# A change to a kernel

A Trainium2 kernel in Tile. Each change is traced through the code before it is run; then its result is given, and at the end why.

## The inputs

From the reference program:

~~~python
D_MODEL = 1024
BATCH = 1
SEQ = 512
DEPTH = 2
DEC_BATCH = 8
DEC_SEQ = 8
PAST_LEN = 4096
PAGE_SIZE = 128
N_MIXERS = 2
EXPAND = 2
D_INNER = EXPAND * D_MODEL
HEAD_DIM = 64
N_HEADS = D_INNER // HEAD_DIM
W_LORA = 96
A_LORA = 96
V_LORA = 64
POOL_WINDOWS = (2, 4, 8, 16)
N_POOL_GROUPS = len(POOL_WINDOWS)
POOL_GROUP = D_INNER // N_POOL_GROUPS
POOL_BUF = max(POOL_WINDOWS) - 1
N_RWKV = (DEPTH + 1) // 2
N_POOL = DEPTH // 2
NORM_EPS = 1e-6
GN_EPS = 64e-5
kernel_name = 'rwkv7_pool_hybrid_step'
_drawn_inputs = setup_inputs
def setup_inputs(seed: int = 0) -> dict:
    key = jax.random.key(seed)
    ks = iter(jax.random.split(key, 64))
    f32 = jnp.float32
    def nrm(shape, s):
        return jax.random.normal(next(ks), shape, f32) * s
    def uni(shape, lo, hi):
        return jax.random.uniform(next(ks), shape, f32, lo, hi)
    D, C, NR, NP = D_MODEL, D_INNER, N_RWKV, N_POOL
    NV = max(NR - 1, 0)
    return {
        'x_prompt': nrm((BATCH, SEQ, D), 1.0),
        'x_sample': nrm((DEC_BATCH, DEC_SEQ, D), 1.0),
        'state_shift': nrm((NR, DEC_BATCH, D), 1.0),
        'state_wkv': nrm((NR, DEC_BATCH, N_HEADS, HEAD_DIM, HEAD_DIM), 0.5),
        'state_pool': nrm((NP, DEC_BATCH, POOL_BUF, C), 1.0),
        'rwkv_norm': 1.0 + nrm((NR, D), 0.05),
        'rwkv_mu': uni((NR, 6, D), 0.0, 1.0),
        'rwkv_w_r': nrm((NR, D, C), D ** -0.5),
        'rwkv_w_k': nrm((NR, D, C), D ** -0.5),
        'rwkv_w_v': nrm((NR, D, C), D ** -0.5),
        'rwkv_w_z': nrm((NR, D, C), D ** -0.5),
        'rwkv_w0': uni((NR, C), -6.0, -1.0),
        'rwkv_w1': nrm((NR, D, W_LORA), D ** -0.5),
        'rwkv_w2': nrm((NR, W_LORA, C), 0.3 * W_LORA ** -0.5),
        'rwkv_a0': nrm((NR, C), 0.1),
        'rwkv_a1': nrm((NR, D, A_LORA), D ** -0.5),
        'rwkv_a2': nrm((NR, A_LORA, C), 0.5 * A_LORA ** -0.5),
        'rwkv_v0': nrm((NV, C), 0.1),
        'rwkv_v1': nrm((NV, D, V_LORA), D ** -0.5),
        'rwkv_v2': nrm((NV, V_LORA, C), 0.5 * V_LORA ** -0.5),
        'rwkv_k_k': 0.85 + nrm((NR, C), 0.05),
        'rwkv_k_a': 1.0 + nrm((NR, C), 0.05),
        'rwkv_r_k': nrm((NR, N_HEADS, HEAD_DIM), 0.1),
        'rwkv_gn_g': 1.0 + nrm((NR, C), 0.05),
        'rwkv_gn_b': nrm((NR, C), 0.02),
        'rwkv_w_o': nrm((NR, C, D), C ** -0.5),
        'pool_norm': 1.0 + nrm((NP, D), 0.05),
        'pool_w_in': nrm((NP, D, 2 * C), D ** -0.5),
        'pool_w_grp': nrm((NP, N_POOL_GROUPS, POOL_GROUP, POOL_GROUP), POOL_GROUP ** -0.5),
        'pool_b_grp': nrm((NP, N_POOL_GROUPS, POOL_GROUP), 0.02),
        'pool_scale': 1.0 + nrm((NP, C), 0.1),
        'pool_w_o': nrm((NP, C, D), C ** -0.5),
        'final_norm': 1.0 + nrm((D,), 0.05),
    }
def setup_inputs(seed=0):
    import zlib
    import numpy as np
    out = dict(_drawn_inputs(seed))
    spreads = {}
    factors = {'rwkv_w1': 4.3, 'rwkv_w2': 4.225, 'rwkv_gn_b': 6.145, 'pool_b_grp': 5.791}
    for name, (base, spread) in spreads.items():
        noise = np.random.default_rng([zlib.crc32(name.encode()), seed]).standard_normal(out[name].shape)
        drawn = base * np.exp(spread * noise) if base else spread * noise
        out[name] = __import__('jax').numpy.asarray(drawn.astype(out[name].dtype))
    for name, factor in factors.items():
        out[name] = (out[name] * factor).astype(out[name].dtype)
    return out
~~~

## The kernel

This version passes the check below. Parts that the changes do not touch are left out, as marked.

~~~python
import numpy as np
import concourse.bass as bass
import concourse.tile as tile
from concourse import mybir
F32 = mybir.dt.float32
F32R = mybir.dt.float32r
I32 = mybir.dt.int32
AF = mybir.ActivationFunctionType
ALU = mybir.AluOpType
PSUM = bass.MemoryType.PSUM
DRAM = bass.MemoryType.DRAM
ET = mybir.EngineType
AX = mybir.AxisListType.X
T = 576
TP = 512
HT = 288
KD = 8
KC = 16
# ... lines 19 to 154 left out
        "618.4 574.7 325.4 381.7 652.8 847.5 "
    ),
}
# ... lines 158 to 163 stand in the diff
    def __getitem__(self, k):
        return self.get()[k]
class Plan:
    ENG = ["PE", "ACT", "DVE", "POOL", "SP", "NIL"]
    LAT = {"PE": {"PE": 0, "ACT": 197, "DVE": 196, "POOL": 224, "SP": 0}, "ACT": {"PE": 230, "ACT": 38, "DVE": 131, "POOL": 159, "SP": 0},
           "DVE": {"PE": 202, "ACT": 128, "DVE": 127, "POOL": 155, "SP": 0}, "POOL": {"PE": 150, "ACT": 75, "DVE": 75, "POOL": 102, "SP": 0},
# ... lines 170 to 173 left out
        self.bufs, self.ops, self.users = {}, [], {}
# ... lines 175 to 177 left out
    def op(self, eng, dur, fn, need=(), use=(), due=0.0, dense=0, work=(0.0, 0.0)):
# ... lines 179 to 181 left out
        if dense in (1, 2):
            work = (dur - 6.0, work[1] or 864.0)
        self.ops.append((eng, float(dur), fn, sorted(set(need)), list(use), float(due), dense, work, label, self.ctx[1]))
        return i
    def order(self):
        ops, bufs = self.ops, self.bufs
        due = [o[5] for o in ops]
# ... lines 189 to 203 left out
        tick, work, warm = 0, 0.0, True
        cand = {e: [] for e in self.ENG}
        taken = {b: [] for b in bufs}
# ... lines 207 to 212 left out
        while any(cand.values()):
            best = None
            for e in self.ENG:
                lo, pick = 1e17, []
                for i in cand[e]:
# ... lines 218 to 226 stand in the diff
                        pick.append((t, i))
                        lo = min(lo, t)
                if not pick:
                    continue
                d = share + RATE * (lo - free[e]) > -1
                t, i = min(((t, i) for t, i in pick if t <= lo),
                           key=lambda x: (ops[x[1]][6] < 3, (ops[x[1]][6] > 0) != d if e == "PE" else 0, due[x[1]], x[1]))
# ... lines 234 to 243 left out
            if e == "PE":
                k = int(t // self.TICK)
                if k != tick:
                    warm = k == tick + 1 and work >= self.WARM
                    tick, work = k, 0.0
# ... lines 249 to 281 left out
def body(tc, nc, a):
    V, S, G, PE, SP = nc.vector, nc.scalar, nc.gpsimd, nc.tensor, nc.sync
    stack = []
    def pool(name, bufs=1, space=None):
# ... lines 286 to 301 left out
    ident, bones, ones = C("ident"), C("bones"), C("ones")
# ... lines 303 to 309 left out
      SP.dma_start(out=cst, in_=a["cst"][:, :CO["xinit"][0]])
      SP.dma_start(out=par, in_=a["par"])
      V.tensor_scalar(out=dcols(0), in0=pcols("w0"), scalar1=0.5, scalar2=None, op0=ALU.mult)
      V.tensor_scalar(out=dcols(1), in0=pcols("a0"), scalar1=0.5, scalar2=None, op0=ALU.mult)
      V.tensor_scalar(out=dcols(2), in0=pcols("kk"), scalar1=0.5, scalar2=None, op0=ALU.mult)
      V.tensor_scalar(out=dcols(3), in0=pcols("kk"), scalar1=-1.0, scalar2=None, op0=ALU.mult)
      V.tensor_scalar(out=dcols(4), in0=pcols("ka"), scalar1=0.5, scalar2=None, op0=ALU.mult)
      V.tensor_scalar(out=dcols(5), in0=pcols("ka"), scalar1=-0.5, scalar2=1.0, op0=ALU.mult, op1=ALU.add)
      V.tensor_tensor(out=dcols(6), in0=pcols("bgrp"), in1=pcols("scale"), op=ALU.mult)
# ... lines 319 to 322 left out
    def split(src, hi, lo, hi_eng=None, lo_eng=None):
        (hi_eng or S).copy(out=hi, in_=src) if (hi_eng or S) is S else hi_eng.tensor_copy(hi, src)
        (lo_eng or V).tensor_tensor(out=lo, in0=src, in1=hi.bitcast(F32), op=ALU.subtract)
    def load_w(src, lo_eng=None, nm="w", pool=None):
        wf = wp.tile([128, 8, 128], F32, tag="wf", name="wf_" + nm)
        SP.dma_start(out=wf, in_=src)
# ... lines 329 to 333 left out
        PE.matmul(out, wh, xh, start=first, stop=False)
        PE.matmul(out, wh, xl, start=False, stop=False)
        PE.matmul(out, wl, xh, start=False, stop=last)
# ... lines 337 to 349 left out
        V.tensor_scalar(out=x, in0=x, scalar1=mul, scalar2=eps, op0=ALU.mult, op1=ALU.add)
        V.tensor_scalar(out=t.bitcast(I32), in0=x.bitcast(I32), scalar1=1, scalar2=None, op0=ALU.logical_shift_right)
        V.tensor_tensor(out=y.bitcast(I32), in0=magic[:, :9], in1=t.bitcast(I32), op=ALU.subtract)
# ... lines 353 to 360 left out
    a_d = [dp.tile([128, T], F32, name=f"a_d{i}") for i in range(KC)]
    p_d = [dp.tile([128, T], F32, name=f"p_d{i}") for i in range(KC)]
    r_d = [dp.tile([128, T], F32, name=f"r_d{i}") for i in range(KC)]
# ... lines 364 to 369 left out
        def op(eng, dur, fn, need=(), use=(), due=0.0, dense=0, work=(0.0, 0.0)):
# ... lines 371 to 373 left out
        def buf(n, *i):
            w = T if n in BUFT and n not in ("sg", "L") else None
            return bf(n, *i)[:, :w] if w else bf(n, *i)
        def dma(dur, out, in_, need=(), use=(), due=0.0):
            def f():
                SP.dma_start(out=out(), in_=in_())
# ... lines 380 to 387 left out
            def f(k=k):
                S.activation(buf("mx", "sq", k), xn[k], AF.Square)
            e = op("ACT", 573, f, [lx[k]], [("mx", "sq", k)], -100)
            for h in range(2):
                def f(k=k, h=h):
                    PE.matmul(buf("s", "ssq", h)[:, :HT], ones, hs(buf("mx", "sq", k), h), start=k == 0, stop=k == KD - 1)
                mms.append(op("PE", 480, f, [e] + mms[-2:-1], [("mx", "sq", k), ("s", "ssq", h)], -100, 2, (0, 1152)))
        rse, urs = [], ("L", "rs")
        rs = lambda: buf(*urs)[:, :T]
        for h in range(2):
            def f(h=h):
                S.activation(hs(rs(), h), buf("s", "ssq", h)[:, :HT], AF.Sqrt, bias=eps_c, scale=1.0 / 1024.0)
            e = op("ACT", 384, f, mms, [("s", "ssq", h), urs], -100)
            def f(h=h):
                V.reciprocal(hs(rs(), h), hs(rs(), h))
# ... lines 403 to 408 left out
            def f(k=k):
                V.scalar_tensor_tensor(out=xn[k], in0=xn[k], scalar=P_("norm", k), in1=rs(), op0=ALU.mult, op1=ALU.mult)
            e = op("DVE", 729, f, rse + mms[2 * k:2 * k + 2], [urs], d)
            E, eng, cc = (V, "DVE", 0.55) if k in DXV else (G, "POOL", 1.0)
            def f(k=k, E=E):
                E.tensor_tensor(out=dx[k][:, 1:TP], in0=xn[k][:, 0:TP - 1], in1=xn[k][:, 1:TP], op=ALU.subtract)
# ... lines 415 to 427 left out
        def mix(i, k, hi, lo, need, use, due, lo_eng, tag="mx"):
            um = (tag, i, k)
            def f():
                V.scalar_tensor_tensor(out=buf(*um), in0=dx[k], scalar=P_("mu", 8 * i + k), in1=xn[k], op0=ALU.mult, op1=ALU.add)
# ... lines 432 to 434 left out
            def f():
                S.copy(out=hi(), in_=buf(*um))
            e = op("ACT", 573, f, [e], [um] + use, due + .5)
            def f():
                (V if lo_eng == "DVE" else G).tensor_tensor(out=lo(), in0=buf(*um), in1=hi().bitcast(F32), op=ALU.subtract)
# ... lines 440 to 442 left out
        def proj(key, inst, ws, wk, xs, xe, tag, nm, due, rows=128):
# ... lines 444 to 458 left out
        for i, nm, wk, oh, ol, due in ((1, "w1", "WZ", th_h, th_l, -60.0), (4, "a1", "WO", xa_h, xa_l, -60.0 + 2)):
# ... lines 460 to 465 left out
                def f(h=h, nm=nm):
                    S.activation(hs(buf("td", nm)[:96], h), buf("s", nm, h)[:96, :HT], AF.Tanh if nm == "w1" else AF.Copy)
                e.append(op("ACT", 291, f, mm, [("td", nm), ("s", nm, h)], due + 9))
            def f(oh=oh, nm=nm):
                S.copy(out=oh, in_=buf("td", nm)[:96])
            x = op("ACT", 573, f, e, [("td", nm)], due + 9)
            def f(oh=oh, ol=ol, nm=nm):
                V.tensor_tensor(out=ol, in0=buf("td", nm)[:96], in1=oh.bitcast(F32), op=ALU.subtract)
# ... lines 474 to 492 left out
                def f(m=m, h=h):
                    S.copy(out=hs(buf("ks", m), h), in_=buf("kv", "k", m, h)[:, :HT])
                ke.append(op("ACT", 291, f, [kmm[h]], [uks, ("kv", "k", m, h)], dk + 6))
            def f(m=m):
                S.activation(buf("kq", m), buf("ks", m), AF.Square, scale=P_("kk", m))
# ... lines 498 to 503 left out
                def f(m=m, h=h):
                    S.copy(out=hs(buf("vs", m), h), in_=buf("kv", "v", m, h)[:, :HT])
                ve.append(op("ACT", 291, f, [vmm[h]], [uvs, ("kv", "v", m, h)], d0 + 6))
            dma(819, lambda m=m: v_d[m], lambda m=m: buf("vs", m), ve, [uvs], d0 + 12)
            def f(m=m):
                V.transpose(buf("vt", m).rearrange("p b c i -> p c b i"), buf("vs", m).rearrange("p (c b j) -> p c b j", b=2, j=32))
# ... lines 510 to 514 left out
            def f(m=m):
                S.copy(out=buf("lh", m), in_=buf("lf", m))
            e = op("ACT", 307, f, [ld], [ulf, ulh], d0 - 4)
            def f(m=m):
                G.tensor_tensor(out=buf("ll", m), in0=buf("lf", m), in1=buf("lh", m).bitcast(F32), op=ALU.subtract)
# ... lines 520 to 530 left out
                    def f(h=h, ps=ps, ut=ut, bias=bias):
                        S.activation(hs(buf(*ut), h), buf(*ps)[:, :HT], AF.Tanh, bias=bias, scale=0.5)
# ... lines 533 to 536 left out
                def f(m=m, h=h, ps=ps):
                    PE.matmul(buf(*ps)[:, :HT], bones, hs(buf("kq", m), h), start=True, stop=True)
                e = op("PE", 480, f, [kqe], [ukq, ps], d0 + 4, 2, (0, 1152))
                smm.append(e)
                def f(m=m, h=h, ps=ps):
                    V.tensor_scalar(out=hs(buf("kq", m), h), in0=buf(*ps)[:, :HT], scalar1=1e-24, scalar2=None, op0=ALU.max)
                e2.append(op("DVE", 365, f, [e], [ukq, ps], d0 + 5))
            def f(m=m):
                V.reciprocal(buf("kq", m), buf("kq", m))
            e = op("DVE", 3669, f, e2, [ukq], d0 + 8)
            def f(m=m):
                V.scalar_tensor_tensor(out=buf("kq", m), in0=buf("ks", m), scalar=D_(2, m), in1=buf("kq", m), op0=ALU.mult, op1=ALU.mult)
# ... lines 549 to 555 left out
            def f(m=m):
                V.tensor_tensor_scan(out=buf("L", m), data0=scan, data1=buf("sg", m), initial=0.0, op0=ALU.mult, op1=ALU.add)
# ... lines 558 to 566 left out
            def f(m=m):
                S.activation(buf("kh", m), buf("ta", m), AF.Identity, bias=D_(5, m), scale=D_(4, m))
            e = op("ACT", 760, f, pre["a1"], [uta, ukh], d0 + 4)
            def f(m=m):
                G.tensor_tensor(out=buf("kh", m), in0=buf("ks", m), in1=buf("kh", m), op=ALU.mult)
            khe = op("POOL", 1360, f, [e] + ke, [uks, ukh], d0 + 5)
            dma(819, lambda m=m: kh_d[m], lambda m=m: buf("kh", m), [khe], [ukh], d0 + 16)
            def f(m=m):
                V.scalar_tensor_tensor(out=buf("ta", m), in0=buf("ta", m), scalar=1.0, in1=buf("kq", m), op0=ALU.add, op1=ALU.mult)
            tae = op("DVE", 669, f, [rec, e], [uta, ukq], d0 + 10)
            def f(m=m):
                V.scalar_tensor_tensor(out=buf("Pp", m), in0=buf("ks", m), scalar=D_(3, m), in1=buf("Pp", m), op0=ALU.mult, op1=ALU.mult)
# ... lines 579 to 582 left out
                def f(m=m, j=j, u=u):
                    V.tensor_tensor(out=buf("BK", m)[:, :, j, :], in0=c9(buf(*u)), in1=c9(buf("Pi", m)), op=ALU.mult)
# ... lines 585 to 595 left out
                def f(m=m, k=k):
                    V.transpose(buf("BT", m)[:, k].rearrange("p b i c -> p c b i"), buf("BS", m)[:, k].rearrange("p (c b j) -> p c b j", b=2, j=32))
# ... lines 598 to 612 left out
                def f(m=m, h=h):
                    S.activation(hs(buf("ks", "z", m), h), buf("kv", "z", m, h)[:, :HT], AF.Silu)
# ... lines 615 to 621 left out
    pa = pool("pa", 1)
# ... lines 623 to 638 left out
    WZ, WO = (tuple([wf] + [wlp.tile([128, 8, 128], F32R, name=f"w{x}_{n}") for x in "hl"]) for n in "zo")
    SETS = {"WZ": WZ, "WO": WO}
    WBUF = {**{s + x: (0, 1) for s in SETS for x in "01"}, "Wf": (0, 1)}
    def buffers(BUF, sb, ps, f32r=lambda n, i: False):
# ... lines 643 to 653 left out
    def weights(op, src, key, inst, due, need=(), lo="DVE", nc_=128):
        wf, wh, wl = (t[:, :, :nc_] for t in SETS[key])
        def f():
            SP.dma_start(out=wf, in_=src)
# ... lines 658 to 661 left out
            def f(sl=sl):
                S.copy(out=wh[:, sl], in_=wf[:, sl])
            e = op("ACT", 520, f, need=[ld], use=[("Wf", key, *inst), (key + str(j), *inst)], due=due)
            def f(sl=sl):
                (V if lo == "DVE" else G).tensor_tensor(out=wl[:, sl], in0=wf[:, sl], in1=wh[:, sl].bitcast(F32), op=ALU.subtract)
            out.append([op(lo, 602 if lo == "DVE" else 1200, f, need=[e], use=[("Wf", key, *inst), (key + str(j), *inst)], due=due + 1)])
        return out
    TT = [128, EXT]
    BUFT = ("ks", "kq", "vs", "td", "Pc", "Pp", "Pi", "ta", "kh", "mx")
    BUF = {**{n: (TT, b) for n, b in (("ks", 2), ("kq", 2), ("vs", 1), ("td", 1), ("sg", 1), ("L", 1), ("Pc", 2), ("Pp", 1),
# ... lines 672 to 676 left out
    plan = Plan()
    plan.nc = nc
# ... lines 679 to 683 left out
    TIb = []
    tail = {}
    def swap_psum():
        psA_cm.__exit__(None, None, None)
        tail["psL"] = tc.tile_pool(name="psL", bufs=1, space=PSUM)
        tail["ps"] = tail["psL"].__enter__()
    def swap_sbuf():
        close()
# ... lines 692 to 714 stand in the diff
           "TI": (0, NTI), "rd": (0, 3), **WBUF}
    LATE, _o = {}, 0
    for n, shape in (("ACC", [KD, T]), ("um", [2, 8, 64]), ("SS", [8, 64]), ("yc", [9, 64]), ("sq", [9, 64]), ("v", [T]), ("zl", [T]), ("zs", [T])):
# ... lines 718 to 728 left out
    def buf(n, *i):
        return late(n) if n in LATE else buf_l(n, *i)
    def v2(t):
        return t.rearrange("p (h i) -> p h i", h=2)
    plan.bufs.update({**{n: b for n, (_, b) in BUF.items()}, **{n: 1 for n in LATE}})
    def op(eng, dur, fn, need=(), use=(), **kw):
        need = list(need)
# ... lines 736 to 746 left out
    by = {}
    rlast = []
    def rproj(m):
        plan.at("r", m)
        due = 7.0 * m + P0 - 40
# ... lines 752 to 764 left out
        for dst, src, u in ((rt, p_d, uP), (kh, kh_d, uK), (vs, v_d, uV)):
            def f(dst=dst, src=src):
                SP.dma_start(out=dst(), in_=src[m])
            ld.append(op("SP", 819, f, use=[u], due=due))
        e1, e4 = [], []
        for h in range(2):
            pk, bk = ("oo", "r", m, h), ("oo", "b", m, h)
            mms = []
            for k in range(KD):
# ... lines 774 to 777 left out
                mms.append(op("PE", 367, f, need=ws[k // 4] + [xre[k]] + mms[-1:], use=[pk, (f"{wn}{k // 4}", "r", m)], due=due + .1 * (8 * h + k),
                              dense=2))
            rlast.append(mms[-1])
            def f(h=h, pk=pk):
                V.tensor_tensor(out=hs(rt(), h), in0=buf(*pk)[:, :HT], in1=hs(rt(), h), op=ALU.mult)
            e1.append(op("DVE", 369, f, need=mms + ld[:1], use=[pk, uP], due=due + 4))
            def f(h=h, pk=pk):
                V.scalar_tensor_tensor(out=hs(kh(), h), in0=buf(*pk)[:, :HT], scalar=P_("rk", m), in1=hs(kh(), h), op0=ALU.mult,
                                       op1=ALU.mult)
            e = op("DVE", 369, f, need=mms + ld[1:2], use=[pk, uK], due=due + 4)
            def f(h=h, bk=bk):
                PE.matmul(buf(*bk)[:, :HT], bones, hs(kh(), h), start=True, stop=True)
            e = op("PE", 490, f, need=[e], use=[bk, uK], due=due + 5, dense=2, work=(0, 1152))
            def f(h=h, bk=bk):
                V.tensor_tensor(out=hs(vs(), h), in0=buf(*bk)[:, :HT], in1=hs(vs(), h), op=ALU.mult)
            e = op("DVE", 369, f, need=[e, ld[2]], use=[bk, uV], due=due + 6)
            def f(h=h):
                S.activation(hs(vs(), h), hs(vs(), h), AF.Identity, bias=P_("gnb", m))
            e4.append(op("ACT", 427, f, need=[e], use=[uV], due=due + 6))
        def f():
            SP.dma_start(out=r_d[m], in_=rt())
        by["r", m] = op("SP", 819, f, need=e1, use=[uP], due=due + 4)
# ... lines 800 to 835 stand in the diff
                    dab = buf("AB", m)[r0:r0 + 64, :, c0:c0 + n, :].rearrange("p h c t -> p c h t")
                    sab = pt_[0:64, 0:n, ac].rearrange("p c (h t) -> p c h t", h=2)
                    if c0 < 8:
                        S.copy(out=dab, in_=sab)
# ... lines 840 to 845 left out
                def f(c0=c0, n=n, q=q, pk=pk, rc=rc, mi=mi):
                    pt_ = buf(*pk).rearrange("p (a b) -> p a b", b=128)
                    V.tensor_tensor(out=buf("W3", m)[:, q, c0:c0 + n, :], in0=pt_[:, 0:n, rc],
                                    in1=mi.unsqueeze(1).broadcast_to([128, n, 64]), op=ALU.mult)
# ... lines 850 to 857 stand in the diff
                evs += [e1, e2]
        by["A", m], by["A8", m] = evs, [am[8, 0], am[8, 1]]
        due += 12
        rdm, xdm = rd[m % 3], xd[m % 3]
# ... lines 862 to 869 left out
            def f(r=r):
                SP.dma_start(out=buf("R", m)[36 * r:36 * r + 36], in_=rdm)
            rr.append(op("SP", 410, f, need=wr, use=[("R", m), ("rd", m)], due=due + 1))
        E, eng, cost = (V, "DVE", 0.5) if m == 0 else (G, "POOL", 1.0)
        def f():
            SP.dma_start(out=buf("X", m).rearrange("p q t -> p (q t)"), in_=a["cst"][0:108, CO["xinit"][0]:CO["xinit"][1]])
# ... lines 876 to 889 left out
        for r in range(3):
            def f(r=r):
                n = len(range(r, 32, 3))
                SP.dma_start(out=xdm[r:32:3].rearrange("q b t -> b q t"), in_=buf("X", m)[36 * r:36 * r + 36, :n])
            xw.append(op("SP", 282, f, need=[x], use=[("X", m), ("rd", m)], due=due))
        TI = Later(lambda: TIb[m % NTI])
        ti = []
# ... lines 897 to 908 stand in the diff
            def f(h=h):
                zm = buf(*pk)
                for c in range(4 * h, 4 * h + 4):
                    for r0 in (0, 64):
                        PE.matmul(zm[r0 + 32:r0 + 64, 32 * c:32 * c + 32], buf("AB", m)[r0:r0 + 32, 1, c, :],
                                  buf("T1", m)[r0:r0 + 32, c, :], start=True, stop=True)
            z1.append(op("PE", 245, f, need=[t1], use=[("AB", m), ("T1", m), pk, ("ZM", m)], due=due + 1, work=(180, 119)))
        z2 = []
        for r0 in (32, 96):
            def f(r0=r0):
                S.copy(out=buf("ZM", m)[r0:r0 + 32].rearrange("p c t -> p (c t)"), in_=buf(*pk)[r0:r0 + 32, 0:256])
            z2.append(op("ACT", 264, f, need=z1, use=[pk, ("ZM", m)], due=due + 2))
        z3 = []
        for h in range(2):
            def f(h=h):
                x12 = buf(*px_)
# ... lines 925 to 936 stand in the diff
        plan.at("c", m)
        due = P0 + (m - 1) * PER + 8
        TI = Later(lambda: TIb[m % NTI])
        uRA, uUV, uSV, uBKT, uPc, uSS, uTI = (("RA", m), ("UV", m), ("SV", m), ("BKT", m), ("Pc", m), ("SS", m), ("TI", m))
        def f():
            SP.dma_start(out=buf("Pc", m), in_=p_d[m])
# ... lines 943 to 946 left out
        def f():
            SP.dma_start(out=fl(buf("UV", m)[64:128]), in_=vrows)
        lUV = op("SP", 819, f, need=rw, use=[uUV], due=due + 2)
        def f():
            SP.dma_start(out=fl(buf("SV", m)[64:128, 0:2]), in_=vrows[:, 0:2])
        lSV = [op("SP", 410, f, use=[uSV], due=due)]
# ... lines 953 to 958 stand in the diff
        def f():
            SP.dma_start(out=buf("SS", m), in_=a["swkv"][m])
        lSS = op("SP", 728, f, use=[uSS], due=due + 10)
        idn = []
        for q in range(2):
            def f(q=q):
                r0 = 64 * q
                S.copy(out=buf("SV", m)[r0:r0 + 64, 2 * q:2 * q + 2, 8, :], in_=v2(ident[r0:r0 + 64, r0:r0 + 64]))
            idn.append(op("ACT", 147, f, need=lSV, use=[uSV], due=due + 10))
        due = P0 + m * PER
# ... lines 969 to 1003 stand in the diff
        for c in range(8):
            d = due + 3 * c
# ... lines 1006 to 1020 stand in the diff
                        V.tensor_copy(o, v2(dsp))
                    else:
                        V.scalar_tensor_tensor(out=o, in0=SV[r0:r0 + 64, 2 * q:2 * q + 2, c, :],
                                               scalar=buf("Pc", m)[r0:r0 + 64, 64 * c + 63:64 * c + 64], in1=v2(dsp),
                                               op0=ALU.mult, op1=ALU.add)
                SVe[c + 1].append(op("DVE", 131 if c == 0 else 196, f, need=[mm, lPc],
                                     use=[ck, uSV, uPc] + ([("FS", m)] if c == 7 else []), due=d, dense=3))
        def f():
# ... lines 1029 to 1052 stand in the diff
                def f(q=q, b=b):
                    S.activation(v2(buf("um", m)[:, q, b, :]), buf("UV", m)[:, 2 * q:2 * q + 2, 8, :], AF.Copy,
                                 scale=C("seq")[:, b:b + 1])
                msk.append(op("ACT", 240, f, need=UVe[8], use=[uUV, ("um", m)], due=due + 12))
        def f():
            G.tensor_tensor(out=buf("SS", m), in0=buf("SS", m),
# ... lines 1059 to 1070 stand in the diff
        def f():
# ... lines 1072 to 1091 stand in the diff
        due = P0 + (m + 1) * PER
        sk, yk, uyc, usq, usm = ("sx", m), ("yy", m), ("yc", m), ("sq", m, 0), ("sm", m)
        ys = by["y", m]
# ... lines 1095 to 1110 stand in the diff
            V.tensor_tensor(out=buf("yc", m)[:, 0:8], in0=buf(*yk).rearrange("p (c i) -> p c i", i=64),
                            in1=sm(1)[:, 0:8].unsqueeze(2).broadcast_to([128, 8, 64]), op=ALU.subtract)
        c9 = dve(602, f, [mn], [usm, yk, uyc], due)
        def f():
            S.activation(buf("sq", m, 0), buf("yc", m), AF.Square)
        sq = op("ACT", 573, f, need=[c8, c9], use=[uyc, usq], due=due + 1)
        def f():
            V.tensor_reduce(out=sm(2), in_=buf("sq", m, 0), op=ALU.add, axis=AX)
        x = dve(669, f, [sq], [usq, usm], due + 2)
        def f():
            V.tensor_scalar(out=sm(2), in0=sm(2), scalar1=1.0 / 64.0, scalar2=GN_EPS, op0=ALU.mult, op1=ALU.add)
# ... lines 1122 to 1126 left out
        def f():
            V.tensor_tensor(out=sm(3).bitcast(I32), in0=magic[:, :9], in1=sm(0).bitcast(I32), op=ALU.subtract)
        x = dve(78, f, [x], [usm], due + 3)
        for _ in range(3):
            def f():
                V.tensor_tensor(out=sm(0), in0=sm(3), in1=sm(3), op=ALU.mult)
            x = dve(78, f, [x], [usm], due + 3)
            def f():
                V.scalar_tensor_tensor(out=sm(0), in0=sm(0), scalar=-0.5, in1=sm(2), op0=ALU.mult, op1=ALU.mult)
            x = dve(78, f, [x], [usm], due + 3)
            def f():
                V.scalar_tensor_tensor(out=sm(3), in0=sm(0), scalar=1.5, in1=sm(3), op0=ALU.add, op1=ALU.mult)
            x = dve(78, f, [x], [usm], due + 3)
        ym = []
        for c0, c1 in ((0, 5), (5, 9)):
            def f(c0=c0, c1=c1):
                yc = buf("yc", m)[:, c0:c1]
                G.tensor_tensor(out=yc, in0=yc, in1=sm(3)[:, c0:c1].unsqueeze(2).broadcast_to([128, c1 - c0, 64]), op=ALU.mult)
            ym.append(op("POOL", 151 + 134 * (c1 - c0), f, need=[x], use=[uyc, usm], due=due + 4))
        ug, uv, uz = ("sq", m, 1), ("v", m), ("zl", m)
        def f():
            SP.dma_start(out=buf("v", m), in_=bv_d[m])
        lv = op("SP", 819, f, need=[by["bv", m]], use=[uv], due=due - 4)
        def f():
            SP.dma_start(out=buf("zl", m), in_=z_d[m])
        lz = op("SP", 819, f, need=[by["z", m]] if m >= NZ else [], use=[uz], due=due - 2)
        gd = []
        for h, (c0, c1) in enumerate(((0, 5), (5, 9))):
            pk = ("pa", "y", m, h)
            def f(c0=c0, c1=c1, pk=pk):
# ... lines 1157 to 1165 stand in the diff
            e = dve(64 + 67 * (c1 - c0), f, [mm, lv], [pk, uv, ug], due + 7)
            def f(c0=c0, c1=c1):
                g = buf(*ug).rearrange("p c i -> p (c i)")[:, 64 * c0:64 * c1]
                G.tensor_tensor(out=g, in0=g, in1=buf("zl", m)[:, 64 * c0:64 * c1], op=ALU.mult)
            e = op("POOL", 151 + 134 * (c1 - c0), f, need=[e, lz], use=[ug, uz], due=due + 8)
            def f(c0=c0, c1=c1):
                S.copy(out=buf("gh", m)[:, 64 * c0:64 * c1], in_=buf(*ug).rearrange("p c i -> p (c i)")[:, 64 * c0:64 * c1])
# ... lines 1173 to 1178 left out
        for mo in range(KD):
            for h in range(2):
# ... lines 1181 to 1185 left out
                mm = op("PE", 367, f, need=gd + ws[mo // 4], use=[("gh", m), ("gl", m), (f"WO{mo // 4}", m), pk],
# ... lines 1187 to 1193 left out
        due = P0 + m * PER - 20.0
# ... lines 1195 to 1206 left out
            def f(h=h, pk=pk):
                S.activation(hs(buf("zs", m), h), buf(*pk)[:, :HT], AF.Silu)
            es.append(op("ACT", 291, f, need=mms, use=[pk, ("zs", m)], due=due + 1.8 * (8 * h + 8)))
        def f():
            SP.dma_start(out=z_d[m], in_=buf("zs", m))
# ... lines 1212 to 1216 left out
        def f(k=k):
            SP.dma_start(out=buf("ACC")[:, k, :], in_=a["xT"][:, k, :])
# ... lines 1219 to 1260 left out
        V.tensor_scalar(out=t, in0=xt, scalar1=P_("pnorm", m), scalar2=None, op0=ALU.mult)
# ... lines 1262 to 1267 left out
    for g in range(4):
        win = 2 << g
        pp, zz = [], []
        for j in range(4):
# ... lines 1272 to 1287 left out
            while w < win:
                dst = ctmp(f"s{m}_{w}", 711)
                lo = 2 * w - 1
# ... lines 1291 to 1337 left out
        V.scalar_tensor_tensor(out=y, in0=X2[:, m, :], scalar=P_("fnorm", m), in1=RS, op0=ALU.mult, op1=ALU.mult)
        SP.dma_start(out=a["o_y"][m], in_=y)
# ... lines 1340 to 1343 left out
def lay_in(i):
    f = np.ascontiguousarray
    A = {n: np.asarray(v) for n, v in i.items()}
# ... lines 1347 to 1381 left out
    return (c(y[None, :512]), c(y[512:].reshape(8, 8, 1024)), c(shp[None, 0:1]), c(wp), c(pl[None, 0:1]),
            c(shp[None, 1:9]), c(ws), c(pl[None, 1:9]))
def kernel(**inputs):
# ... lines 1385 to 1391 stand in the diff
        aps[n] = nc.dram_tensor("in_" + n, v.shape, mybir.dt.from_np(v.dtype), kind="ExternalInput").ap()
    for n, s in OUTS.items():
        aps[n] = nc.dram_tensor(n, s, F32, kind="ExternalOutput").ap()
# ... lines 1395 to 1398 left out
~~~

## The check

Each version is built for the chip and then run in the instruction-level simulator with its race detector on. The run must end, and the outputs must be finite and agree with the reference within bounds. A version can fail by a data race, a semaphore race, a deadlock, NaN or inf, wrong values, a read of memory that it has not written, or a refusal by the build. The simulator fills memory that was never written with NaN and refuses most reads of bytes that still belong to an earlier tile. Tile gives a tile its slot at its first write; tiles of one tag take their slots in the order in which the code first writes them, while other ready work may be reordered; a deadlock over slots is found when the kernel is built.

## Change 1, to the kernel above

~~~diff
--- before.py
+++ after.py
@@ -158,6 +158,7 @@
 DUE = {f"{_s}.{_i}": float(_v) for _s, _t in DUES.items() for _i, _v in enumerate(_t.split()) if _v != "-"}
 DXV, MK, ML, MV, MZ, MR = (0, 1), (0, 1, 2, 3), (), (0, 2, 4, 6), (), (0, 2, 4, 6)
 NTI, NZ = 3, 2
+NRA = 3
 class Later:
     def __init__(self, get):
         self.get = get
@@ -218,9 +219,11 @@
                     t = max(ready[i], free[e])
                     if ops[i][6] == 1 and share < 0:
                         t = max(t, free[e] - share / RATE)
+                    new = {}
                     for u in ops[i][4]:
                         if u not in held:
-                            q, n = taken[u[0]], bufs[u[0]]
+                            q, n = taken[u[0]], bufs[u[0]] - new.get(u[0], 0)
+                            new[u[0]] = new.get(u[0], 0) + 1
                             if len(q) >= n:
                                 t = max(t, done.get(q[-n], 1e18))
                     if t < 1e17:
@@ -692,23 +695,20 @@
         close()
         tail["lp"] = pool("lp", 1)
         for i in range(NTI):
-            TIb.append(tail["lp"].tile([128, 9, 64], F32, name=f"TI{i}"))
+            TIb.append(tail["lp"].tile([128, 9, 128], F32, name=f"TI{i}"))
     plan.at("x", 0)
     b1 = plan.op("NIL", 0, swap_psum, fps)
     b2 = plan.op("NIL", 0, swap_sbuf, fps + fsb)
     def clear():
         for i in range(NTI):
-            for r0 in (32, 96):
-                G.memset(TIb[i][r0:r0 + 32, :, 0:32], 0.0)
-            for r0 in (0, 64):
-                G.memset(TIb[i][r0:r0 + 32, 8, 32:64], 0.0)
+            G.memset(TIb[i], 0.0)
     b3 = plan.op("POOL", 700 * NTI, clear, [b2], due=-1000)
     rd = [dp.tile([36, 32, 32], F32, name=f"rd{i}") for i in range(3)]
     xd = [dp.tile([32, 36, 32], F32, name=f"xd{i}") for i in range(3)]
-    BUF = {"RA": ([128, 3, T], 4), "BK": ([128, 9, 128], 1), "Pc": ([128, T], 2), "UV": ([128, 4, 9, 32], 2),
+    BUF = {"RA": ([128, 9, 256], NRA), "BK": ([128, 9, 128], 1), "Pc": ([128, T], 2), "UV": ([128, 4, 9, 32], 2),
            "SV": ([128, 4, 9, 32], 2), "BKT": ([128, 128, 9], 2), "W3": ([128, 2, 9, 64], 4),
            "AB": ([128, 2, 9, 32], 2), "R": ([108, 32, 32], 1), "X": ([108, 11, 32], 1), "tm": ([108, 11, 32], 1),
-           "T1": ([128, 8, 32], 1), "ZM": ([128, 8, 32], 1), "rhs": ([128, 64], 2), "rhs8": ([128, 64], 1),
+           "T1": ([128, 8, 32], 1), "ZM": ([128, 8, 32], 1), "rhs": ([128, 128], 2), "rhs8": ([128, 128], 1),
            "FS": ([128, 64], 1), "sm": ([128, 4, 9], 2),
            "gh": ([128, T], 2), "gl": ([128, T], 2),
            "pa": (None, 2), "yy": (None, 1), "ch": (None, 2), "sx": (None, 1), "oo": (None, 2),
@@ -800,36 +800,42 @@
         def f():
             SP.dma_start(out=bv_d[m], in_=vs())
         by["bv", m] = op("SP", 819, f, need=e4, use=[uV], due=due + 20)
+    def ra(m, q, c):
+        return buf("RA", m)[64 * q:64 * q + 64, c].rearrange("p (s j) -> p s j", j=64)[:, 2 * q:2 * q + 2]
     def prep(m):
         plan.at("p", m)
         due = P0 + (m - 2) * PER
         uRA = ("RA", m)
         def f():
-            SP.dma_start(out=buf("RA", m)[0:64, 0, :], in_=a_d[m][0:64])
+            SP.dma_start(out=buf("RA", m)[0:64, :, 64:128], in_=a_d[m][0:64].rearrange("p (c j) -> p c j", j=64))
         l1 = op("SP", 410, f, use=[uRA], due=due - 10)
         def f():
-            SP.dma_start(out=buf("RA", m)[64:128, 2, :], in_=a_d[m][64:128])
+            SP.dma_start(out=buf("RA", m)[64:128, :, 128:192], in_=a_d[m][64:128].rearrange("p (c j) -> p c j", j=64))
         l2 = op("SP", 410, f, use=[uRA], due=due - 10)
         def f():
-            SP.dma_start(out=buf("RA", m)[:, 1, :], in_=r_d[m])
+            for r0, o in ((0, 0), (64, 192)):
+                SP.dma_start(out=buf("RA", m)[r0:r0 + 64, :, o:o + 64], in_=r_d[m][r0:r0 + 64].rearrange("p (c j) -> p c j", j=64))
         l3 = op("SP", 819, f, need=[by["r", m]], use=[uRA], due=due - 10)
         def f():
             SP.dma_start(out=buf("BK", m), in_=bk_d[m].rearrange("p (c x) -> p c x", x=128))
         l4 = op("SP", 1638, f, use=[("BK", m)], due=due - 10)
         evs, rde, last, am = [], [[], [], [], []], [], {}
         for c0, n in ((0, 4), (4, 4), (8, 1)):
+            pks = [("pa", "A", m, c0, q) for q in range(2)]
+            def f(c0=c0, n=n, pks=pks):
+                pts = [buf(*pk).rearrange("p (a b) -> p a b", b=128) for pk in pks]
+                for c in range(c0, c0 + n):
+                    for q in range(2):
+                        r0 = 64 * q
+                        PE.matmul(pts[q][:, c - c0, :], buf("BK", m)[r0:r0 + 64, c, :],
+                                  ra(m, q, c), start=True, stop=True)
+            mm = op("PE", 224 * n + 200, f, need=[l1, l2, l3, l4], use=[uRA, ("BK", m), *pks, ("AB", m), ("W3", m)], due=due + c0, work=(213 * n, 460 * n))
             for q in range(2):
                 r0 = 64 * q
-                pk = ("pa", "A", m, c0, q)
-                def f(c0=c0, n=n, q=q, r0=r0, pk=pk):
-                    pt_ = buf(*pk).rearrange("p (a b) -> p a b", b=128)
-                    for c in range(c0, c0 + n):
-                        PE.matmul(pt_[:, c - c0, :], buf("BK", m)[r0:r0 + 64, c, :],
-                                  buf("RA", m)[r0:r0 + 64, q:q + 2, 64 * c:64 * c + 64], start=True, stop=True)
-                mm = op("PE", 218 * n, f, need=[l1, l2, l3, l4], use=[uRA, ("BK", m), pk, ("AB", m), ("W3", m)], due=due + c0, work=(213 * n, 230 * n))
+                pk = pks[q]
+                plan.n += q
                 am[c0, q] = mm
-                ac = slice(0, 64) if q == 0 else slice(64, 128)
-                rc = slice(64, 128) if q == 0 else slice(0, 64)
+                ac, rc = slice(64 - r0, 128 - r0), slice(r0, r0 + 64)
                 mi, ms = (C("mi"), C("ms")) if c0 < 8 else (C("mi8"), C("ms8"))
                 def f(c0=c0, n=n, q=q, r0=r0, pk=pk, ac=ac, ms=ms):
                     pt_ = buf(*pk).rearrange("p (a b) -> p a b", b=128)
@@ -850,8 +856,8 @@
                 e1 = op("DVE", 68 + 67 * n, f, need=[mm, e], use=[pk, ("W3", m)], due=due + c0)
                 def f(c0=c0, n=n, q=q, pk=pk, ac=ac, ms=ms):
                     pt_ = buf(*pk).rearrange("p (a b) -> p a b", b=128)
-                    dst = buf("RA", m)[64:128, 0, :] if q == 0 else buf("RA", m)[0:64, 2, :]
-                    V.tensor_tensor(out=dst[:, 64 * c0:64 * (c0 + n)].rearrange("p (c j) -> p c j", j=64),
+                    r1 = 64 - r0
+                    V.tensor_tensor(out=buf("RA", m)[r1:r1 + 64, c0:c0 + n, 64 + r0:128 + r0],
                                     in0=pt_[64:128, 0:n, ac], in1=ms[64:128].unsqueeze(1).broadcast_to([64, n, 64]),
                                     op=ALU.mult)
                 e2 = op("DVE", 68 + 67 * n, f, need=[mm, e], use=[pk, uRA], due=due + c0)
@@ -897,12 +903,13 @@
         for q in range(4):
             def f(q=q):
                 r0, h = 64 * (q // 2) + 32 * (q % 2), q % 2
-                SP.dma_start(out=TI[r0:r0 + 32, :, 32 * h:32 * h + 32], in_=xdm[:, 9 * q:9 * q + 9])
+                SP.dma_start(out=TI[r0:r0 + 32, :, 64 * (q // 2) + 32 * h:64 * (q // 2) + 32 * h + 32], in_=xdm[:, 9 * q:9 * q + 9])
             ti.append(op("SP", 205, f, need=xw, use=[("TI", m), ("rd", m)], due=due + 3))
         due += 5
         def f():
-            V.transpose(buf("T1", m), TI[:, 0:8, 0:32])
-        t1 = op("DVE", 335, f, need=ti, use=[("TI", m), ("T1", m)], due=due)
+            for r0 in (0, 64):
+                V.transpose(buf("T1", m)[r0:r0 + 64], TI[r0:r0 + 64, 0:8, r0:r0 + 32])
+        t1 = op("DVE", 670, f, need=ti, use=[("TI", m), ("T1", m)], due=due)
         pk, px_ = ("pa", "z", m), ("pa", "x", m)
         z1 = []
         for h in range(2):
@@ -925,12 +932,12 @@
                 for c in range(4 * h, 4 * h + 4):
                     for r0 in (0, 64):
                         PE.matmul(x12[r0:r0 + 32, 32 * c:32 * c + 32], buf("ZM", m)[r0 + 32:r0 + 64, c, :],
-                                  TI[r0 + 32:r0 + 64, c, 32:64], start=True, stop=True)
+                                  TI[r0 + 32:r0 + 64, c, r0 + 32:r0 + 64], start=True, stop=True)
             z3.append(op("PE", 360, f, need=z2, use=[("ZM", m), px_, ("TI", m)], due=due + 3, work=(180, 60)))
         z4 = []
         for r0 in (0, 64):
             def f(r0=r0):
-                S.copy(out=TI[r0:r0 + 32, 0:8, 32:64], in_=buf(*px_)[r0:r0 + 32, 0:256].rearrange("p (c t) -> p c t", t=32))
+                S.copy(out=TI[r0:r0 + 32, 0:8, r0 + 32:r0 + 64], in_=buf(*px_)[r0:r0 + 32, 0:256].rearrange("p (c t) -> p c t", t=32))
             z4.append(op("ACT", 264, f, need=z3, use=[px_, ("TI", m)], due=due + 4))
         by["TI", m], by["TI8", m] = z4, ti
     def recur(m):
@@ -953,6 +960,11 @@
         def f():
             SP.dma_start(out=fl(buf("SV", m)[0:64, 2:4]), in_=vrows[:, 2:4])
         lSV.append(op("SP", 410, f, use=[uSV], due=due))
+        def f():
+            for q in range(2):
+                G.memset(buf("SV", m)[64 * q:64 * q + 64, 2 * q:2 * q + 2, 0, :], 0.0)
+        lSV.append(op("POOL", 240, f, use=[uSV], due=due))
+        plan.n -= 1
         def f():
             SP.dma_start(out=buf("BKT", m), in_=bkt_d[m].rearrange("k b j a x -> (k b j) (a x)").rearrange("p (i c) -> p i c", c=9))
         lBKT = op("SP", 1638, f, need=rw, use=[uBKT], due=due + 3)
@@ -969,35 +981,23 @@
         UVe, SVe, ust, pa_ = {}, {0: lSV}, {}, {}
         def hop_rhs(c, tile, lo, need, due):
             def f():
-                RA, SV = buf("RA", m), buf("SV", m)
-                rh = tile()[:, lo:lo + 64]
-                for q in range(2):
-                    r0, k0 = 64 * q, 64 - 64 * q
-                    if c == 0:
-                        PE.matmul(rh[r0:r0 + 64], RA[k0:k0 + 64, 2 * q, 0:64], SV[k0:k0 + 64, 2 * q:2 * q + 2, c, :],
-                                  start=True, stop=True)
-                    else:
-                        PE.matmul(rh[r0:r0 + 64], RA[:, 2 * q, 64 * c:64 * c + 64], SV[:, 2 * q:2 * q + 2, c, :],
-                                  start=True, stop=True)
+                PE.matmul(tile()[:, lo:lo + 128], buf("RA", m)[:, c, 64:192], buf("SV", m)[:, :, c, :], start=True, stop=True)
             return f
         def hop(c, bk, key, lo, need, due):
             tile = lambda: buf(*key)
             dn = 3 if c < 8 else 0
             rk = (bk, m, c)
-            mm = op("PE", 165, hop_rhs(c, tile, lo, need, due), need=need, use=[uRA, uSV, key], due=due, work=(110, 267 if dn else 100), dense=dn)
+            mm = op("PE", 224, hop_rhs(c, tile, lo, need, due), need=need, use=[uRA, uSV, key], due=due, work=(213, 512), dense=dn)
             def f():
-                S.copy(out=buf(*rk), in_=tile()[:, lo:lo + 64])
-            e = op("ACT", 104, f, need=[mm], use=[key, rk], due=due, dense=dn)
+                S.copy(out=buf(*rk), in_=tile()[:, lo:lo + 128])
+            e = op("ACT", 157, f, need=[mm], use=[key, rk], due=due, dense=dn)
             def f():
-                for q in range(2):
-                    r0 = 64 * q
-                    PE.matmul(tile()[r0:r0 + 64, lo + 64:lo + 128], TI[r0:r0 + 64, c, :], buf(*rk)[r0:r0 + 64],
-                              start=True, stop=True)
-            mm = op("PE", 165, f, need=[e] + (by["TI", m] if c < 8 else by["TI8", m]), use=[key, rk, uTI], due=due, work=(110, 86), dense=dn)
+                PE.matmul(tile()[:, lo + 128:lo + 256], TI[:, c, :], buf(*rk), start=True, stop=True)
+            mm = op("PE", 224, f, need=[e] + (by["TI", m] if c < 8 else by["TI8", m]), use=[key, rk, uTI], due=due, work=(213, 512), dense=dn)
             es = []
             for q in range(2):
                 def f(q=q):
-                    S.copy(out=buf("UV", m)[0:64, 2 * q:2 * q + 2, c, :], in_=v2(tile()[64 * q:64 * q + 64, lo + 64:lo + 128]))
+                    S.copy(out=buf("UV", m)[0:64, 2 * q:2 * q + 2, c, :], in_=v2(tile()[64 * q:64 * q + 64, lo + 128 + 64 * q:lo + 192 + 64 * q]))
                 es.append(op("ACT", 104, f, need=[mm, lUV], use=[key, uUV], due=due, dense=dn))
             return es
         ck = ("ch", m)
@@ -1006,15 +1006,13 @@
             by["slot", m, c] = len(plan.ops)
             UVe[c] = hop(c, "rhs", ck, 0, SVe[c] + by["A", m], d)
             def f(c=c):
-                for q in range(2):
-                    PE.matmul(buf(*ck)[64 * q:64 * q + 64, 128:192], buf("BKT", m)[:, 64 * q:64 * q + 64, c],
-                              buf("UV", m)[:, 2 * q:2 * q + 2, c, :], start=True, stop=True)
-            mm = op("PE", 165, f, need=UVe[c] + [lBKT], use=[ck, uBKT, uUV], due=d, work=(110, 267), dense=3)
+                PE.matmul(buf(*ck)[:, 256:384], buf("BKT", m)[:, :, c], buf("UV", m)[:, :, c, :], start=True, stop=True)
+            mm = op("PE", 224, f, need=UVe[c] + [lBKT], use=[ck, uBKT, uUV], due=d, work=(213, 512), dense=3)
             SVe[c + 1] = []
             for q in range(2):
                 def f(c=c, q=q):
                     r0 = 64 * q
-                    dsp = buf(*ck)[r0:r0 + 64, 128:192]
+                    dsp = buf(*ck)[r0:r0 + 64, 256 + 64 * q:320 + 64 * q]
                     SV = buf("SV", m)
                     o = SV[r0:r0 + 64, 2 * q:2 * q + 2, c + 1, :] if c < 7 else v2(buf("FS", m)[r0:r0 + 64])
                     if c == 0:
@@ -1029,24 +1027,23 @@
             SP.dma_start(out=a["o_wkvp"][m], in_=buf("FS", m))
         op("SP", 182, f, need=SVe[8], use=[("FS", m)], due=due + PER)
         sk = ("sx", m)
-        rst = []
-        for j in range(4):
-            def f(j=j):
-                RA, SS = buf("RA", m), buf("SS", m)
-                t = buf(*sk)[:, 0:128].rearrange("p (s t) -> p s t", s=2)
-                for b in (2 * j, 2 * j + 1):
-                    for q in range(2):
-                        r0 = 64 * q
-                        PE.matmul(t[r0:r0 + 64, :, 8 * b:8 * b + 8], SS[r0:r0 + 64, b, :],
-                                  RA[r0:r0 + 64, q:q + 2, TP + 8 * b:TP + 8 * b + 8], start=True, stop=True)
-            rst.append(op("PE", 330, f, need=[lSS] + by["A8", m], use=[uRA, uSS, sk], due=due + 3, work=(100, 57)))
+        def f():
+            SS = buf("SS", m)
+            t = buf(*sk)[:, 0:128].rearrange("p (s t) -> p s t", s=2)
+            for b in range(8):
+                for q in range(2):
+                    r0 = 64 * q
+                    PE.matmul(t[r0:r0 + 64, :, 8 * b:8 * b + 8], SS[r0:r0 + 64, b, :],
+                              ra(m, q, 8)[:, :, 8 * b:8 * b + 8], start=True, stop=True)
+        plan.n += 3
+        rst = [op("PE", 700, f, need=[lSS] + by["A8", m], use=[uRA, uSS, sk], due=due + 3, work=(400, 228))]
         rse = []
         for q in range(2):
             def f(q=q):
-                S.copy(out=buf("RA", m)[64 * q:64 * q + 64, q:q + 2, TP:T],
+                S.copy(out=ra(m, q, 8),
                        in_=buf(*sk)[64 * q:64 * q + 64, 0:128].rearrange("p (s t) -> p s t", s=2))
             rse.append(op("ACT", 158, f, need=rst, use=[uRA, sk], due=due + 4))
-        UVe[8] = hop(8, "rhs8", sk, 0, rse + idn + by["A", m], due + 5)
+        UVe[8] = hop(8, "rhs8", sk, 128, rse + idn + by["A", m], due + 5)
         msk = []
         for q in range(2):
             for b in range(8):
@@ -1059,12 +1056,12 @@
                             in1=buf("Pc", m)[:, TP + 7:T:8].unsqueeze(2).broadcast_to([128, 8, 64]), op=ALU.mult)
         ssm = op("POOL", 1001, f, need=rst + [lPc], use=[uSS, uPc], due=due + 8)
         pk = ("pa", "S", m)
-        pm = []
-        for q in range(2):
-            def f(q=q):
+        def f():
+            for q in range(2):
                 PE.matmul(buf(*pk)[64 * q:64 * q + 64, :], buf("BKT", m)[:, 64 * q:64 * q + 64, 8],
                           buf("um", m)[:, q].rearrange("p b i -> p (b i)"), start=True, stop=True)
-            pm.append(op("PE", 460, f, need=msk[8 * q:8 * q + 8] + [lBKT], use=[uBKT, ("um", m), pk], due=due + 18, work=(450, 1444)))
+        plan.n += 1
+        pm = [op("PE", 1000, f, need=msk + [lBKT], use=[uBKT, ("um", m), pk], due=due + 18, work=(860, 2888))]
         def f():
             V.tensor_tensor(out=buf("SS", m), in0=buf("SS", m), in1=buf(*pk).rearrange("p (b i) -> p b i", i=64), op=ALU.add)
         e = op("DVE", 602, f, need=pm + [ssm], use=[uSS, pk], due=due + 18)
@@ -1072,20 +1069,27 @@
             SP.dma_start(out=a["o_wkvs"][m], in_=buf("SS", m))
         op("SP", 728, f, need=[e], use=[uSS], due=due + 24)
         ys = []
-        for c in range(9):
-            key, lo = (("yy", m), 64 * c) if c < 8 else (sk, 128)
-            def f(c=c, key=key, lo=lo):
+        for cs in ((0, 1, 2, 3), (4, 5, 6, 7), (8,)):
+            key, lo = (("yy", m), 0) if cs[0] < 8 else (sk, -128)
+            def f(cs=cs, key=key, lo=lo):
                 RA, SV, UV, W3 = (buf(n, m) for n in ("RA", "SV", "UV", "W3"))
-                o = buf(*key)[:, lo:lo + 64]
-                for q in range(2):
-                    r0 = 64 * q
-                    if c > 0:
-                        PE.matmul(o[r0:r0 + 64], RA[r0:r0 + 64, 1, 64 * c:64 * c + 64],
-                                  SV[r0:r0 + 64, 2 * q:2 * q + 2, c, :], start=True, stop=False)
-                for q in range(2):
-                    PE.matmul(o[64 * q:64 * q + 64], W3[:, q, c, :], UV[:, 2 * q:2 * q + 2, c, :], start=c == 0, stop=True)
-            nd = UVe[c] + by["A", m] + (SVe[c] if c < 8 else rse + idn)
-            ys.append(op("PE", 325 if c else 165, f, need=nd, use=[uRA, uSV, uUV, ("W3", m), key], due=due + (3 * c + 4 if c < 8 else 12), work=(240 if c else 100, 403 if c else 173)))
+                t = buf(*key)
+                for c in cs:
+                    for q in range(2):
+                        r0, o = 64 * q, lo + 64 * c
+                        if c > 0:
+                            PE.matmul(t[r0:r0 + 64, o:o + 64], RA[r0:r0 + 64, c, 3 * r0:3 * r0 + 64],
+                                      SV[r0:r0 + 64, 2 * q:2 * q + 2, c, :], start=c in (1, 8), stop=False, skip_group_check=True)
+                for c in cs:
+                    for q in range(2):
+                        r0, o = 64 * q, lo + 64 * c
+                        PE.matmul(t[r0:r0 + 64, o:o + 64], W3[:, q, c, :], UV[:, 2 * q:2 * q + 2, c, :], start=False, stop=True,
+                                  skip_group_check=True)
+            nd = by["A", m] + [x for c in cs for x in UVe[c] + (SVe[c] if c < 8 else rse + idn)] + ys[:1]
+            n = len(cs)
+            ys.append(op("PE", 240 * n + 200, f, need=nd, use=[uRA, uSV, uUV, ("W3", m), key], due=due + (3 * cs[-1] + 4 if n > 1 else 12),
+                         work=(220 * n, 403 * n)))
+            plan.n += n - 1
         by["y", m] = ys
     def after(m):
         plan.at("o", m)
@@ -1095,16 +1099,16 @@
         sm = lambda j: buf("sm", m)[:, j]
         dve = lambda dur, f, need, use, due: op("DVE", dur, f, need=need, use=use, due=due)
         def f():
-            V.tensor_reduce(out=sm(0)[:, 8:9], in_=buf(*sk)[:, 128:192], op=ALU.add, axis=AX)
-        r8 = dve(131, f, [ys[8]], [sk, usm], due)
+            V.tensor_reduce(out=sm(0)[:, 8:9], in_=buf(*sk)[:, 384:448], op=ALU.add, axis=AX)
+        r8 = dve(131, f, [ys[2]], [sk, usm], due)
         def f():
             V.tensor_reduce(out=sm(0)[:, 0:8], in_=buf(*yk).rearrange("p (c i) -> p c i", i=64), op=ALU.add, axis=AX)
-        r9 = dve(598, f, ys[:8], [yk, usm], due)
+        r9 = dve(598, f, ys[:2], [yk, usm], due)
         def f():
             V.tensor_scalar(out=sm(1), in0=sm(0), scalar1=1.0 / 64.0, scalar2=None, op0=ALU.mult)
         mn = dve(73, f, [r8, r9], [usm], due)
         def f():
-            V.tensor_scalar(out=buf("yc", m)[:, 8], in0=buf(*sk)[:, 128:192], scalar1=sm(1)[:, 8:9], scalar2=None,
+            V.tensor_scalar(out=buf("yc", m)[:, 8], in0=buf(*sk)[:, 384:448], scalar1=sm(1)[:, 8:9], scalar2=None,
                             op0=ALU.subtract)
         c8 = dve(192, f, [mn], [usm, sk, uyc], due)
         def f():
@@ -1157,9 +1161,9 @@
                 for c in range(c0, c1):
                     for q in range(2):
                         r0 = 64 * q
-                        PE.matmul(buf(*pk)[r0:r0 + 64, 64 * (c - c0):64 * (c - c0) + 64], buf("yc", m)[r0:r0 + 64, c, :],
-                                  ident[r0:r0 + 64, r0:r0 + 64], start=True, stop=True)
-            mm = op("PE", 165 * (c1 - c0), f, need=[ym[h]], use=[pk, uyc, ug], due=due + 6, work=(110 * (c1 - c0), 105 * (c1 - c0)))
+                        PE.matmul(buf(*pk)[r0:r0 + 64, 64 * (c - c0):64 * (c - c0) + 64], buf("yc", m)[:, c, :],
+                                  ident[:, r0:r0 + 64], start=True, stop=True)
+            mm = op("PE", 118 * (c1 - c0) + 150, f, need=[ym[h]], use=[pk, uyc, ug], due=due + 6, work=(110 * (c1 - c0), 105 * (c1 - c0)))
             def f(c0=c0, c1=c1, pk=pk):
                 V.scalar_tensor_tensor(out=buf(*ug).rearrange("p c i -> p (c i)")[:, 64 * c0:64 * c1], in0=buf(*pk)[:, :64 * (c1 - c0)], scalar=P_("gng", m),
                                        in1=buf("v", m)[:, 64 * c0:64 * c1], op0=ALU.mult, op1=ALU.add)
@@ -1385,7 +1389,7 @@
     import concourse.bacc as bacc
     from concourse.bass_utils import run_bass_kernel_spmd
     ins = lay_in(inputs)
-    nc = bacc.Bacc("TRN2", target_bir_lowering=False, num_devices=1)
+    nc = bacc.Bacc("TRN2", target_bir_lowering=False, num_devices=1, dynamic_dma_scratch_size=1024)
     aps, arrays = {}, {}
     for n, v in ins.items():
         arrays["in_" + n] = v
~~~

### Trace

1. The hunks in order.
- `NRA = 3`; the planner counts new slots per op.
- `TIb` widens to [128,9,128] and is fully zeroed.
- `RA` becomes [128,9,256]×3, `rhs` and `rhs8` [128,128]; helper `ra`.
- `prep`: new RA loads, A matmuls merged over q into two "pa" banks, new mask destinations.
- TI writes, transpose, z3 and z4 move to diagonal blocks.
- Memset of `SV` chunk 0.
- `hop` and the state update become single 128-row matmuls in "ch" and "sx".
- `rst` and `pm` merged; hop 8 uses `lo=128`.
- `ys` grouped, with new `start` flags; `after` reads sk 384:448.
- The yc transpose takes 128 rows.
- DMA scratch is 1024.

2. Is the RA layout consistent? Per chunk there are four 64-column slots.
- Rows 0:64: r in slot 0, a in slot 1. Rows 64:128: a in slot 2, r in slot 3.
- `ra(m,0,c)` is slots 0:2, (r,a); `ra(m,1,c)` is slots 2:4, (a,r).
- `ac` is 64:128 for q=0 and 0:64 for q=1. The old kernel had q=0 as (a,r) with `ac` 0:64, so both the order and the slices flip together.
- `e2` writes rows 64:128 of columns 64:128 for q=0, and rows 0:64 of columns 128:192 for q=1. Columns 64:192 are then written on all 128 rows, which covers the `hop_rhs` stationary.
- `ys` reads columns `3*r0`: 0:64 on rows 0:64 and 192:256 on rows 64:128, both r.
- `rse` writes back through the same `ra(m,q,8)` that `rst` read. The layout agrees throughout.

3. Do the merged A matmuls collide? Rows 0 and 64 alternate, but `pts[q]` are separate "pa" tiles, hence separate banks; n=4 fills 512 columns each. Both "pa" slots are taken together, and the `new` count makes the planner wait for both. The readers release them without needing another "pa" slot.

4. Does the 128-row hop read unwritten SV?
- It reads `SV[:, :, c, :]`. Rows 64:128 of 0:2 and rows 0:64 of 2:4 come from the two `lSV` DMAs.
- The diagonal blocks come from the new memset (c=0, appended to `lSV`, which is `SVe[0]`), from `SVe[c]` (c=1..7) and from `idn` (c=8).
- For c=0 the old code skipped the state rows; zeros there give the same sum.
- Output partitions 0:64 are RA columns 64:128 (q=0), useful in columns 0:64; q=1 is useful at partitions and columns 64:128. The off-diagonal blocks are finite products.
- `TI[:, c, :]` is block diagonal after `G.memset(TIb[i], 0.0)`, so output rows 0:64 use only rhs rows 0:64. The copy takes columns `lo+128+64*q` on rows 64q, the diagonal blocks.
- The state update writes 256:384 and is read at `256+64*q`, again diagonal. `UV` rows 0:64 come from `es`, rows 64:128 from `lUV`.

5. TI reuse with NTI=3: the DMAs refill the diagonal 32×32 blocks, z4 refills the upper block for chunks 0..7, and all else stays zero. The transpose reads `r0:r0+32` columns on rows r0..r0+64, the same content as the old 0:32 columns. Every byte read has a writer.

6. Bank "sx": `rst` uses 0:128, hop 8 uses 128:256 and 256:384, y8 uses -128+512 = 384:448, matching `after`. For cs=(8,), the first matmul has `start=True` per q on separate quadrants, and the W3 matmul then adds. Correct.

7. Written-bits in "yy". The Trainium skill, PSUM — Partial Sum Buffer, states that a starting matmul clears the bits of the whole bank on the quadrants it writes, and a non-starting one overwrites where bits are clear and adds where set.
- Group (0..3): c=1 starts for q=0 (partitions 0:64) and q=1 (64:128), clearing both halves and writing 64:128. c=2,3 overwrite 128:256.
- Second loop: c=0 finds clear bits at 0:64 and overwrites; c=1..3 add.
- Group (4..7): no start; columns 256:512 are clear since group 0, and `ys[:1]` orders it afterwards. First loop overwrites, second adds.
- For m>0 the c=1 start clears the earlier head's bits. The sums are right.

8. Row tiles in one bank. The same page says two TensorE writes at the same time from different row tiles of one tiling mode into one bank and quadrant collide, while different column tiles may share a bank.
- `ys` first loop: q=0 is row tile 0 into partitions 0:64, q=1 is row tile 64 into partitions 64:128. With four chunks back to back, each quadrant is written by one row tile only. The second loop uses all 128 rows, as in the old sequence of 64-row then 128-row writes, and belongs to another tiling mode.
- `rst`: same pairing, row r0 into partitions r0, now 16 matmuls in one op instead of four. The quadrants remain disjoint per row tile.
- Hop 8 now writes 128:256 with 128 rows after `rse`, which needs `rst`.
- If the race detector judged by bank alone, the old q pair would already have met it; the deciding fact is the disjoint quadrants.

9. The yc transpose. Old: stationary `yc[r0:r0+64, c, :]` (64×64), moving the identity block, giving out[i,t] = yc[r0+t, i]. New: stationary `yc[:, c, :]` (128×64), moving `ident[:, r0:r0+64]`, giving sum over p of yc[p,i]·δ(p, r0+t), the same value provided yc is finite on all rows, which `c8` and `c9` write. Output of 64 partitions at r0, row tile 0: legal.

10. Space per partition.
- RA: 4×6912 = 27648 becomes 3×9216 = 27648.
- TI: +3×2304 = 6912. rhs and rhs8: +768. Growth is 7680 bytes.
- The scratch falls to 1024; the Trainium skill, SBUF — State Buffer, gives a 16 KiB reserve, so about 15 KiB is freed. All printed DMAs issue from SP, so the Pool descriptor ring is not loaded by them. The total cannot be formed from the printed lines.

11. Slots with RA at 3. `prep(m)` runs two periods ahead, so RA m, m+1, m+2 are live; RA m+3 waits for `ys` of m. Nothing in `recur(m)` needs `prep(m+3)` by data. A cycle via "pa" is possible only in a bad order: RA m+3 is first written by its load DMAs, and the A matmuls take "pa" only after them. The planner admits an op only once the slot's earlier holder is done, and emits in that order. The op takes "AB" and "W3" in the same step, counted likewise. Lines 234 to 243 and 249 to 281 of the planner are left out.

12. Weighing. No fault follows from the printed lines. The riskiest new access is the non-starting W3 matmul of c=0 and the group (4..7) in "yy", closed by `start=c in (1, 8)` and `ys[:1]`. Remaining risks are a build refusal over space, a refusal over group checks, a slot deadlock with three RA slots, and a row-tile conflict report. The forecast is a pass.

Verdict before the run: it passes the check (chance of passing: 66 in 100).

### Result

The version read memory that it had not written, or went out of bounds.

~~~text
RuntimeError: Attempt to read data for sbuf tensor RA0_4156 (id: 424) accessed memory that's potentially conflicting with
  - L15_3763 (line 654, 
~~~

## Trying a fix

The message, cut after L15, refuses a read of `RA0` bytes that still belong to tile `L15_3763`. In `prep`, the function behind `e2` now computes `r1 = 64 - r0` and slices `64 + r0:128 + r0`, but its header `def f(c0=c0, n=n, q=q, pk=pk, ac=ac, ms=ms):` does not bind `r0`. The planner calls it after `prep` has moved on; the last printed loop, `for r0 in (0, 64)`, leaves `r0` at 64. Both q then write rows 0:64, columns 128:192. Rows 64:128, columns 64:128 stay unwritten, and `hop_rhs` reads them in 64:192. The old body used only `q`. A repair can freeze `r0` when the op is made; the header is a place for that. The other printed functions that changed bind or loop over their own `r0`.

~~~diff
--- before.py
+++ after.py
@@ -855,5 +855,5 @@
                                     in1=mi.unsqueeze(1).broadcast_to([128, n, 64]), op=ALU.mult)
                 e1 = op("DVE", 68 + 67 * n, f, need=[mm, e], use=[pk, ("W3", m)], due=due + c0)
-                def f(c0=c0, n=n, q=q, pk=pk, ac=ac, ms=ms):
+                def f(c0=c0, n=n, q=q, r0=r0, pk=pk, ac=ac, ms=ms):
                     pt_ = buf(*pk).rearrange("p (a b) -> p a b", b=128)
                     r1 = 64 - r0
~~~

With `r0` bound, q=0 fills rows 64:128 of columns 64:128 and q=1 fills rows 0:64 of columns 128:192 in all nine chunks, so the stationary operand of `hop_rhs` is written in full. The patch adds no op, tile or byte. The build already succeeded, so space and slots hold. What remains is what the refusal hid: the written bits in "yy", the row tiles that alternate there, and values. Each looks sound, so a pass is likely. Chance of passing: 83 in 100.

The patched version passed the check.

The pass confirms that freezing `r0` in the `e2` closure was enough for this check; the patched version was not run on a chip. It cures the fault: both mask products reach their own blocks, with no order added and nothing of the change given up. "The old body used only `q`" is too narrow: it also read `c0`, `n`, `pk`, `ac` and `ms`, all bound as defaults. No other place to mend shows.

## Why change 1 failed

The rule that decides the case is Python's: a closure looks up a name that is neither a parameter nor set in its own body when it runs, not when it is made. The printed lines of `Plan.op` only append `fn` to `self.ops`. The lines that call it are left out; that the body runs after `prep` has returned is inferred from this, and the message and the pass of the patch fit it. Before the change, `dst` was chosen by `q`, which the signature froze.

The code settles that a chip would be harmed too (not run): the stationary operand would hold stale bytes in place of the q=0 block.

The trace in hindsight. Step 2 went wrong: "`e2` writes rows 64:128 of columns 64:128 for q=0 … Columns 64:192 are then written on all 128 rows". It put `r0 = 64 * q` into the body as if `f` ran inside the loop. The signature two lines above `r1 = 64 - r0` binds `q` but not `r0`, while an earlier closure of the same loop has `r0=r0`. Comparing the free names of the edited body with its defaults would have shown this.

Step 4 checked the writers of `SV` for the 128-row hop but took the `RA` operand from step 2. "The layout agrees throughout" and step 12's "No fault follows from the printed lines" are false. Step 12 also misplaced the risk: it called the "yy" accumulation the riskiest new access, and its remaining risks leave out a read of unwritten `RA` bytes. The patched version passed with the "yy" flags as the change wrote them. The growth of 7680 bytes in step 10 and the sx columns in step 6 recount correctly.

To carry over. When an edit brings a loop variable into the body of a closure that a planner runs later, check that its value is fixed when the closure is made, for example by a default, or that the body sets it itself from such values. If neither holds, work out the destination with the value that the variable has when the closure runs, and recheck who writes each block that is read.
